# A change to a kernel

A Trainium2 kernel in raw Bass. Each change is traced through the code before it is run; then its result is given, and at the end why.

## The inputs

From the reference program:

~~~python
D_MODEL = 1024
BATCH = 1
SEQ = 1024
DEPTH = 2
GRID_W = 64
CTX_LEN = 256
N_MIXERS = 4
EPS = 1e-6
ROPE_THETA = 10000.0
BLOCK = 128
N_FOURIER_GROUPS = 4
FOURIER_GROUP = D_MODEL // N_FOURIER_GROUPS
CONV_WIDTH = 3
MLA_HEADS = 16
MLA_Q_RANK = 256
MLA_KV_RANK = 128
MLA_NOPE = 128
MLA_ROPE = 64
MLA_V = 128
MLA_SCALE = (MLA_NOPE + MLA_ROPE) ** -0.5
GQA_Q_HEADS = 16
GQA_KV_HEADS = 4
GQA_GROUP = GQA_Q_HEADS // GQA_KV_HEADS
GQA_HEAD_DIM = 64
GQA_SCALE = GQA_HEAD_DIM ** -0.5
WINDOW = 128
N_EXPERTS = 16
N_EXPERT_GROUPS = 4
EXPERTS_PER_GROUP = N_EXPERTS // N_EXPERT_GROUPS
TOP_K = 2
EXPERT_FF = 256
N_FOURIER_LAYERS = (DEPTH + 3) // N_MIXERS
N_CONV_LAYERS = (DEPTH + 2) // N_MIXERS
N_MLA_LAYERS = (DEPTH + 1) // N_MIXERS
N_GQA_LAYERS = DEPTH // N_MIXERS
kernel_name = "hybrid_interleaved_diffusion_backbone"
~~~

The reference program's inputs, by name, type and shape:

~~~text
x: float32 [1, 1024, 1024]
c: float32 [1, 1024]
ctx: float32 [1, 256, 1024]
c_ctx: float32 [1024]
w_ada: float32 [2, 1024, 6144]
b_ada: float32 [2, 6144]
norm_mix: float32 [2, 1024]
norm_ffn: float32 [2, 1024]
fourier_w_out: float32 [1, 1024, 1024]
conv_w_in: float32 [1, 1024, 3072]
conv_w: float32 [1, 3, 1024]
conv_w_out: float32 [1, 1024, 1024]
mla_w_in: float32 [0, 1024, 448]
mla_q_norm: float32 [0, 256]
mla_kv_norm: float32 [0, 128]
mla_w_uq: float32 [0, 256, 3072]
mla_w_ukv: float32 [0, 128, 4096]
mla_q_gain: float32 [0, 192]
mla_k_gain: float32 [0, 192]
mla_w_out: float32 [0, 2048, 1024]
gqa_w_in: float32 [0, 1024, 1536]
gqa_q_gain: float32 [0, 64]
gqa_k_gain: float32 [0, 64]
gqa_sink: float32 [0, 16]
gqa_w_out: float32 [0, 1024, 1024]
router_w: float32 [1024, 16]
router_bias: float32 [16]
moe_w_gate: float32 [2, 16, 1024, 256]
moe_w_up: float32 [2, 16, 1024, 256]
moe_w_down: float32 [2, 16, 256, 1024]
~~~

## The kernel

This version passes the check below. Parts that the changes do not touch are left out, as marked.

~~~python
import numpy as np
from contextlib import ExitStack
import concourse.bass as bass
from concourse import mybir
P = 128
SEQ, D = 1024, 1024
NT = SEQ // P
NC = D // P
BANK = 512
GROUPS, GROUP = 4, 256
EXPERTS, EGROUPS, PER_GROUP, TOP = 16, 4, 4, 2
FF = 256
PAIRS = SEQ * TOP
MAX_SLOTS = (PAIRS + EXPERTS * (P - 1)) // P
ADA = 6 * D
ADA_ROWS = 2
ADA_BLOCK = D * ADA_ROWS // (D // P)
# ... lines 18 to 40 left out
def shape_constants():
# ... lines 42 to 48 left out
    e = np.arange(EXPERTS)
    t[:, C_TRI:C_TRI + EXPERTS ** 2] = (e[None, :] < e[:, None]).reshape(-1)
    t[:, C_STEP:C_STEP + NT] = P * np.arange(NT)
    t[:, C_STEP] = -1
    for m, (first, step) in enumerate(TILES):
# ... lines 54 to 58 left out
def backbone(nc, x, c, w_ada, b_ada, norm_mix, norm_ffn, fourier_w_out, conv_w_in, conv_w, conv_w_out,
# ... lines 60 to 63 left out
    ds = bass.ds
    def sem(name):
        return top.enter_context(nc.semaphore(name))
# ... lines 67 to 74 left out
        def put(self, name, shape, dt=f32):
            t = nc.alloc_sbuf_tensor_at(name, shape, dt, offset=self.at)
            self.at += (width(shape) + 31) // 32 * 32
            return t
# ... lines 79 to 82 left out
    X = keep.put("X", [P, NT, D])
    XS = [keep.put(f"XS{i}", [P, D]) for i in range(2)]
    ROWS = keep.put("ROWS", [P, 4, D])
# ... lines 86 to 88 left out
    RW = keep.put("RW", [P, NC, EXPERTS])
    RB = keep.put("RB", [P, EXPERTS])
# ... lines 91 to 101 left out
    SEID = keep.put("SEID", [P, MAX_SLOTS + 1], i32)
    POSI = keep.put("POSI", [P, TOP, NT], u32)
    ENDI = keep.put("ENDI", [P, EXPERTS], i32)
    SQ = keep.put("SQ", [P, D])
    ada_at = keep.at
    ACC = keep.put("ACC", [P, ADA])
    WA = [keep.put(f"WA{i}", [P, ADA_ROWS, D]) for i in range(2)]
# ... lines 109 to 112 left out
    FAB = r.put("FAB", [P, 2, D])
    FAA = r.put("FAA", [P, 2, D])
    r = Region(fourier_at)
    XN = r.put("XN", [P, NT, D])
    fold_at = r.at
    FB = r.put("FB", [P, 4, D])
    fa_at = r.at
    FA = r.put("FA", [P, 4, D])
    tables_at = r.at
    TB = r.put("TB", [P, N_TABLE])
    ef_at = r.at
    EF = [r.put(f"EF{i}", [P, 2, 2, N_FREQ]) for i in range(2)]
    assert r.at <= base + width(arena.shape) - 32, (r.at - base, width(arena.shape))
    r = Region(fa_at)
    FAAB = r.put("FAAB", [P, D])
    FAAA = r.put("FAAA", [P, D])
    WAE = Region(ef_at).put("WAE", [P, 2, ADA_ROWS, D])
    FT = Region(fourier_at).put("FT", [P, NC, SEQ])
    WF = Region(fold_at).put("WF", [P, NC, D])
    VS = Region(ada_at - width(SQ.shape)).put("VS", [P, 2, N_FOLD])
    ST = Region(ada_at - width(SQ.shape)).put("ST", [EXPERTS, SEQ])
    r = Region(phase)
    RAW = r.put("RAW", [P, 2, 2, NC, FF])
    scratch_at = r.at
    WH = [r.put(f"WH{i}", [P, 2, NC, FF], f32r) for i in range(2)]
    WL = [r.put(f"WL{i}", [P, 2, NC, FF], f32r) for i in range(2)]
    XTL = r.put("XTL", [P, NC, P], f32r)
    SG = r.put("SG", [P, FF])
    assert r.at <= base + width(arena.shape) - 32, (r.at - base, width(arena.shape))
    r = Region(base)
    WDR = r.put("WDR", [P, 2, FF // P, D])
# ... lines 144 to 156 stand in the diff
    H = [r.put(f"H{i}", [P, D]) for i in range(4)]
    HTM = [r.put(f"HTM{i}", [P, NC, P]) for i in range(2)]
    r = Region(scratch_at + 2 * width(WH[0].shape))
    SMALL = r.put("SMALL", [P, 24, NT, EXPERTS])
    TINY = r.put("TINY", [P, 24, 40])
    ROWHOT = r.put("ROWHOT", [P, TOP * NT, P])
    SLOTHOT = r.put("SLOTHOT", [P, TOP * NT, 2, MAX_SLOTS])
    assert r.at <= base + width(arena.shape) - 32, (r.at - base, width(arena.shape))
    r = Region(phase)
    HTH = r.put("HTH", [P, NC, SEQ], f32r)
    HTL = r.put("HTL", [P, NC, SEQ], f32r)
    zt_at = r.at
    ZT = r.put("ZT", [P, NC, SEQ])
    u_at = r.at
    U = r.put("U", [P, SEQ + 2])
    assert r.at <= base + width(arena.shape) - 32, (r.at - base, width(arena.shape))
    NF = Region(u_at).put("NF", [P, D])
    rows_at = base + width(X.shape) + 2 * width(XS[0].shape)
    r = Region(rows_at)
    WINL = [r.put(f"WINL{i}", [P, NC, P], f32r) for i in range(2)]
    WINH = [r.put(f"WINH{i}", [P, NC, P], f32r) for i in range(2)]
    r = Region(rows_at)
    WINR = [r.put(f"WINR{i}", [P, NC, P]) for i in range(2)]
    r = Region(ada_at - width(SQ.shape))
    CB = [r.put(f"CB{i}", [P, BANK]) for i in range(2)]
# ... lines 182 to 185 left out
    XN2 = Region(zt_at).put("XN2", [P, NT, D])
    WOR = Region(phase).put("WOR", [P, NC, D])
    r = Region(phase)
    WOL, WOH = r.put("WOL", [P, NC, D], f32r), r.put("WOH", [P, NC, D], f32r)
    r = Region(ada_at + width(ACC.shape))
    ZH = [r.put(f"ZH{i}", [P, NC, P], f32r) for i in range(2)]
    ZL = [r.put(f"ZL{i}", [P, NC, P], f32r) for i in range(2)]
    PS = top.enter_context(nc.psum_tensor("PS", [P, 8, BANK], f32))
    def bank(i, n=1):
        return PS[:, i:i + n, :].rearrange("p b n -> p (b n)")
    h_dram = [nc.dram_tensor(f"h_dram{i}", [SEQ, D], f32, kind="Internal").ap() for i in range(2)]
    x_dram = [nc.dram_tensor(f"x_dram{i}", [SEQ + P, D], f32, kind="Internal").ap() for i in range(2)]
    consts_in, small_in, c_in, tables_in = sem("consts_in"), sem("small_in"), sem("c_in"), sem("tables_in")
    vectors_in, vectors_tr, warm = sem("vectors_in"), sem("vectors_tr"), sem("warm")
    bias_in, norm_row_in, out_done = (
        sem(n) for n in ("bias_in", "norm_row_in", "out_done"))
    wf_in = [sem(f"wf_in{i}") for i in range(GROUPS)]
    wout_in = [sem(f"wout_in{i}") for i in range(4)]
    x_in = [sem(f"x_in{i}") for i in range(4)]
    res_in = [sem(f"res_in{i}") for i in range(NT)]
    wa_in = [sem(f"wa_in{i}") for i in range(4)]
    win_in = [sem(f"win_in{i}") for i in range(2)]
    h_stored = [sem(f"h_stored{i}") for i in range(4)]
    gathered = [[sem(f"gathered{layer}_{i}") for i in range(2)] for layer in range(2)]
# ... lines 210 to 216 stand in the diff
    (y_added, moe_done, scores_T, pt_scaled, rs_ready, scaled, acc_clear, wa_used, silu_c, sq_done, var_ready, sd_ready, folds, cols_mm, cols_ready, step1_mm, pt_act,
     pt_dve, ef_ready, step2_mm, vs_ready, ft_act, ft_dve, rows_mm, row_evac, y_mm, x_ready, h_ready, h_tr,
     hT_ready, router_mm, scores_tr, mask_ready, rank_mm, hot_ready, table_mm, routed, xt_tr, xt_act, xt_dve,
     gu_mm, silu_g, he_ready, he_tr, yd_mm, yo_ready, xn2_ready, conv_tr, hT_act,
     win_free, wout_high, wout_low, z_high, z_low, win_high, win_low, hT_high, hT_dve, cin_mm, cb_ready, bb_ready, u_ready, z_ready, u_zero) = (
        sem(n) for n in ("y_added moe_done scores_T pt_scaled rs_ready scaled acc_clear wa_used silu_c sq_done var_ready sd_ready folds cols_mm cols_ready step1_mm "
                         "pt_act pt_dve ef_ready step2_mm vs_ready ft_act ft_dve rows_mm row_evac y_mm x_ready "
                         "h_ready h_tr hT_ready router_mm scores_tr mask_ready rank_mm hot_ready table_mm routed "
                         "xt_tr xt_act xt_dve gu_mm silu_g he_ready he_tr yd_mm yo_ready "
                         "xn2_ready conv_tr hT_act win_free wout_high wout_low z_high z_low win_high win_low hT_high hT_dve cin_mm cb_ready bb_ready u_ready z_ready u_zero").split())
    odd_mm, pt_odd_done = sem("odd_mm"), sem("pt_odd_done")
    act_step, dve_step = sem("act_step"), sem("dve_step")
    block = top.enter_context(nc.Block())
    ODD_BANKS = (0, 1, 4, 5)
    PAIR_LOOPS = (MAX_SLOTS - 3) // 2
    PARTS = (1, 2, 0)
    NORMS = ((0, 1, 2, 3), (4, 5), (6,), (7,))
    ADA_MIXER = 2 * D // ADA_BLOCK
    ADA_EARLY = ADA_MIXER // 4
    ADA_LOADS = ADA_EARLY + (N_ADA - ADA_MIXER) // 2
    WA_ALL = [WA[0][:], WA[1][:], WAE[:, 0], WAE[:, 1]]
    ALWAYS = PAIRS // P // 2
    PIECES = 4
    HALF = EXPERTS // 2
    def piece_of(t, i):
        return t[:, :, 2 * i:2 * i + 2, :].rearrange("p j c f -> p j (c f)")
    def down_part(e, f):
        return WDR[:, ds(e & 1, 1), f, :].rearrange("p r n -> p (r n)")
    def raw_piece(e, i):
        return RAW[:, ds(e & 1, 1), :, 2 * i:2 * i + 2, :].rearrange("p r j c f -> p (r j) (c f)")
# ... lines 247 to 250 left out
    def load_ada(sp, layer, piece, pair, par):
        src = w_ada[layer].rearrange("(p k) n -> p k n", k=NC)[:, ADA_ROWS * pair:ADA_ROWS * (pair + 1), ds(piece * D, D)]
# ... lines 253 to 255 left out
    def rows_of(t, layer, m):
        first, step = (m * P, 1) if layer else TILES[m]
        return t[ds(first, P, step=step), :]
# ... lines 259 to 261 left out
    def slots_used(engine):
        return engine.value_load(SEID[0:1, MAX_SLOTS:MAX_SLOTS + 1], min_val=PAIRS // P, max_val=MAX_SLOTS)
    @block.sync
    def _(sp):
# ... lines 266 to 283 left out
        sp.sem_inc(raw_in[1], 32)
        sp.sem_inc(down_in[1], 16)
        def end_of(e):
            return sp.value_load(ENDI[0:1, ds(e, 1)], min_val=1, max_val=MAX_SLOTS)
        def load_gate_up(layer, e, par):
            for j, w in enumerate((moe_w_gate, moe_w_up)):
                src = w[layer].rearrange("e d f -> (e d) f")[ds(e * D, D), :].rearrange("(p c) f -> p c f", p=P)
                sp.dma_start(RAW[:, par, j], src).then_inc(raw_in[par], 16)
        def load_down(layer, e, par):
            src = moe_w_down[layer].rearrange("e f d -> (e f) d")[ds(e * FF, FF), :].rearrange("(f p) d -> p f d", p=P)
            sp.dma_start(WDR[:, par], src).then_inc(down_in[par], 16)
        for layer in range(2):
# ... lines 296 to 307 left out
            def after_down(e):
                sp.wait_ge(yd_mm, end_of(e) + b)
# ... lines 310 to 322 left out
            after_down(EXPERTS - 3)
            load_down(layer, EXPERTS - 1, 1)
            if layer == 0:
                def load_win(j, part, par):
                    src = conv_w_in[0].rearrange("(c p) (s n) -> p c s n", p=P, s=3)[:, :, part, ds(j * P, P)]
# ... lines 328 to 343 left out
                with sp.Fori(1, NC // 2) as i:
                    for k in range(2):
                        for n in range(3):
                            sp.wait_ge(cin_mm, 6 * i + (3 * k + n - 1))
                            sp.sem_inc(win_free, 1)
# ... lines 349 to 362 left out
    def _(pool):
# ... lines 364 to 376 left out
        def scatter(layer, s):
            pool.wait_ge(yo_ready, s + (layer * MAX_SLOTS + 1))
            if s:
                pool.wait_ge(y_scattered[layer], 16 * s)
                pool.sem_inc(y_added, 1)
# ... lines 382 to 389 left out
        for layer in range(2):
# ... lines 391 to 405 left out
            for i in range(PAIR_LOOPS):
# ... lines 407 to 413 left out
                with pool.Else():
                    pool.wait_ge(y_added, 2 * i + (layer * MAX_SLOTS - 1))
                    pool.sem_inc(y_added, 2)
# ... lines 417 to 420 left out
            with pool.Else():
                pool.wait_ge(y_scattered[layer], (used + (used & 1)) * 16)
                pool.sem_inc(y_added, MAX_SLOTS - 2 * PAIR_LOOPS)
            pool.sem_inc(y_added, 1)
            pool.sem_inc(moe_done, 1)
    @block.scalar
    def _(act):
# ... lines 428 to 455 left out
        for t in range(4, NT):
            nc.scalar.activation(XN[:, t, :], XN[:, t, :], ACT.Copy, scale=RS[:, t:t + 1]).then_inc(scaled, 1)
        def pt_odd(dt):
            act.wait_ge(odd_mm, dt + 1)
            nc.scalar.activation(PT[:, dt, :, 0:256], bank(ODD_BANKS[dt % 4]).rearrange("p (s n) -> p s n", s=2),
                                 ACT.Copy).then_inc(pt_odd_done, 1)
        def pt_evac(dt):
            act.wait_ge(step1_mm, dt + 1)
            nc.scalar.activation(PT[:, dt, :, 512:640], bank(3)[:, 0:256].rearrange("p (s n) -> p s n", s=2),
                                 ACT.Copy).then_inc(pt_act, 1)
        def pt_scale(g):
            act.wait_ge(pt_dve, 2 * g + 1)
            nc.scalar.activation(PT[:, 2 * g], PT[:, 2 * g], ACT.Copy,
                                 scale=AC[:, 1, 2 * g:2 * g + 1]).then_inc(pt_scaled, 1)
        def mix_evac(ch):
# ... lines 471 to 474 left out
            nc.scalar.activation(VS[:, ch % 2, :], bank(b + 1)[:, 0:N_FOLD], ACT.Copy).then_inc(vs_ready, 1)
            nc.scalar.activation(FT[:, ch, 768:1024].rearrange("p (b n) -> p b n", b=2), PS[:, b:b + 2, N_FOLD:BANK],
                                 ACT.Copy).then_inc(ft_act, 1)
# ... lines 478 to 499 left out
        for m, (first, step) in enumerate(TILES):
            act.dma_start(X[:, m, :], x_rows[ds(first, P, step=step), :]).then_inc(res_in[m], 16)
        def row_evac_act(n, row, b):
            act.wait_ge(rows_mm, n)
            nc.scalar.activation(row, bank(b, 2), ACT.Copy).then_inc(row_evac, 1)
        row_evac_act(1, G1, 6)
        def tile_high(m):
            if m >= 2:
                act.wait_ge(y_mm, NT + m - 1)
            nc.scalar.activation(ZH[m % 2][:], tile_of(ZT, m), ACT.Copy).then_inc(z_high, 1)
        for layer in range(2):
# ... lines 511 to 515 left out
            def transposed(m):
# ... lines 517 to 519 left out
                nc.scalar.activation(HTM[m % 2][:].rearrange("p c n -> p (c n)"), bank(4, 2),
                                     ACT.Copy).then_inc(hT_ready, 1)
# ... lines 522 to 538 left out
            square_of(6)
            for m in range(2, 6):
                transposed(m)
            root(NORMS[2])
            transposed(6)
            square_of(7)
            root(NORMS[3])
            transposed(7)
            for half in range(2):
                act.wait_ge(router_mm, layer * NT + 4 * half + 4)
                nc.scalar.activation(ST[:, half * BANK:(half + 1) * BANK], bank(6 + half)[0:EXPERTS, :],
                                     ACT.Sigmoid).then_inc(scores_T, 1)
            b = layer * MAX_SLOTS
            def xt_high(s):
                act.wait_ge(xt_tr, s + (b + 1))
                nc.scalar.activation(XTH[:].rearrange("p c n -> p (c n)"), bank(0, 2),
                                     ACT.Copy).then_inc(xt_act, 1)
            def weights_high(s, par, pieces=range(PIECES)):
                e = act.value_load(SEID[0:1, ds(s, 1)], min_val=0, max_val=EXPERTS - 1)
                if 0 in pieces:
                    act.wait_ge(raw_in[0], even_loaded(e, layer, 32))
                    act.wait_ge(raw_in[1], odd_loaded(e, layer, 32))
                for i in pieces:
                    nc.scalar.activation(piece_of(WH[par], i), raw_piece(e, i), ACT.Copy).then_inc(w_high, 1)
# ... lines 563 to 574 stand in the diff
                nc.scalar.activation(SG[:], bank(2)[:, 0:FF], ACT.Silu).then_inc(silu_g, 1)
            def slot(s, par):
                down_high(s - 1)
                weights_high(s + 1, 1 - par, (2, 3))
                gate(s)
                xt_high(s + 1)
                weights_high(s + 2, par, (0, 1))
            def load_ada_block(q, k):
                act.wait_ge(wa_used, 4 * q + (N_ADA + k - 1))
                load_ada(act, 1, q, k, k % 2)
            act.wait_ge(routed, layer + 1)
            used = slots_used(act)
            weights_high(0, 0)
            weights_high(1, 1)
            xt_high(0)
            act.wait_ge(gu_mm, b + 1)
            if layer:
                act.wait_ge(he_ready, b)
            nc.scalar.activation(SG[:], bank(2)[:, 0:FF], ACT.Silu).then_inc(silu_g, 1)
            xt_high(1)
            weights_high(2, 0, (0, 1))
            if layer == 0:
                with act.Fori(0, ADA_MIXER // 4) as q:
                    for k in range(4):
                        slot(4 * q + (1 + k), 1 - k % 2)
                        load_ada_block(q, k)
            with act.Fori(0 if layer else ADA_MIXER // 2, ALWAYS) as i:
                for k in range(2):
                    slot(2 * i + (1 + k), 1 - k)
            with act.Fori(ALWAYS, PAIR_LOOPS) as i:
                with act.If(used > 2 * i):
                    for k in range(2):
# ... lines 607 to 616 stand in the diff
                gate(MAX_SLOTS - 2)
                xt_high(MAX_SLOTS - 1)
                down_high(MAX_SLOTS - 2)
                gate(MAX_SLOTS - 1)
                down_high(MAX_SLOTS - 1)
            with act.Else():
                act.wait_ge(w_high, 2 * PIECES * PAIR_LOOPS + ((b + 3) * PIECES - 2))
                act.sem_inc(silu_g, 2)
# ... lines 625 to 631 stand in the diff
                        act.wait_ge(x_back[m], 16)
                        squares(X[:, m, :], m)
                    root(tiles)
                def high(n, par, loads, used):
                    if used is not None:
                        act.wait_ge(cin_mm, used)
                    act.wait_ge(win_in[par], loads * 16)
                    nc.scalar.activation(WINH[par][:], WINR[par][:], ACT.Copy).then_inc(win_high, 1)
                high(0, 0, 1, None)
                high(1, 1, 1, None)
                for ch in range(NC):
                    act.wait_ge(conv_tr, ch + 1)
                    if ch >= 2:
                        act.wait_ge(hT_dve, ch - 1)
                    nc.scalar.activation(HTF[ch % 2][:], bank(6 - 2 * (ch % 2), 2), ACT.Identity,
                                         scale=AC[:, 1, ch:ch + 1], bias=AC[:, 0, ch:ch + 1]).then_inc(hT_act, 1)
                def c_gate(j):
                    act.wait_ge(cin_mm, 3 * j + 1)
                    act.wait_ge(u_ready, 2 * j)
                    for half in range(2):
                        nc.scalar.activation(CB[half][:], bank(3 * half), ACT.Copy).then_inc(cb_ready, 1)
                def b_gate(j, read):
                    act.wait_ge(cin_mm, 3 * j + 3)
                    if read is not None:
                        act.wait_ge(z_ready, read)
                    for half in range(2):
                        nc.scalar.activation(BB[:, half * BANK:(half + 1) * BANK], bank(3 * half + 2),
                                             ACT.Copy).then_inc(bb_ready, 1)
                act.wait_ge(cin_mm, 1)
                for half in range(2):
                    nc.scalar.activation(CB[half][:], bank(3 * half), ACT.Copy).then_inc(cb_ready, 1)
# ... lines 663 to 686 left out
                for q in range(4):
                    act.wait_ge(wout_in[q], 16)
                    nc.scalar.activation(WOH[:, 2 * q:2 * q + 2, :], WOR[:, 2 * q:2 * q + 2, :],
                                         ACT.Copy).then_inc(wout_high, 1)
    @block.vector
    def _(dve):
        V = nc.vector
# ... lines 694 to 699 left out
        def rstd(tiles=range(NT)):
# ... lines 701 to 705 left out
            V.tensor_scalar(var, SS[:, cols], 1.0 / D, EPS, ALU.mult, ALU.add).then_inc(var_ready, 1)
# ... lines 707 to 714 left out
        for t in range(4):
            dve.wait_ge(scaled, t + 1)
            V.scalar_tensor_tensor(out=FB[:, t, :], in0=XN[:, t, :], scalar=RS[:, t:t + 1], in1=XN[:, t + 4, :],
                                   op0=ALU.mult, op1=ALU.subtract).then_inc(folds, 1)
# ... lines 719 to 722 left out
        V.tensor_tensor(FAB[:], FA[:, 0:2, :], FA[:, 2:4, :], ALU.subtract).then_inc(folds, 1)
        link(V.tensor_tensor(FAA[:], FA[:, 0:2, :], FA[:, 2:4, :], ALU.add))
        dve.wait_ge(folds, 5)
        V.tensor_tensor(FAAB[:], FAA[:, 0, :], FAA[:, 1, :], ALU.subtract).then_inc(folds, 1)
        V.tensor_tensor(FAAA[:], FAA[:, 0, :], FAA[:, 1, :], ALU.add).then_inc(folds, 1)
        def ada_block(layer, piece, pair, par, loads, step_at):
            dst = ACC[:, ds(piece * D, D)]
# ... lines 730 to 765 left out
        link(V.scalar_tensor_tensor(out=AC[:, 1, :], in0=bank(6)[:, NC:2 * NC], scalar=1.0, in1=NM[:, 0, :],
                                    op0=ALU.add, op1=ALU.mult))
# ... lines 768 to 771 left out
        link(V.tensor_tensor(SHS[:, 1, :], pairs[:, 0], pairs[:, 1], ALU.subtract))
# ... lines 773 to 785 left out
        def mix_evac(ch):
# ... lines 787 to 789 left out
            V.tensor_tensor(FT[:, ch, 0:256], u[:, 0:256], v[:, 0:256], ALU.subtract)
            V.tensor_tensor(FT[:, ch, 512:640], u[:, 256:384], v[:, 256:384], ALU.subtract)
# ... lines 792 to 817 left out
        def tile_low(m):
            dve.wait_ge(z_high, m + 1)
            V.tensor_tensor(ZL[m % 2][:], tile_of(ZT, m), ZH[m % 2][:].bitcast(f32), ALU.subtract).then_inc(z_low, 1)
        for layer in range(2):
# ... lines 822 to 892 left out
            link(V.tensor_tensor(biased, scores, RB[:, None, :].to_broadcast([P, NT, EXPERTS]), ALU.add))
# ... lines 894 to 919 left out
            for i, mk in enumerate((m1, m2)):
# ... lines 921 to 933 left out
            counts = tiny(12, EXPERTS)
            link(V.tensor_tensor(counts, before[:, NT - 1, :], total[:, NT - 1, :], ALU.add))
            over = t3(15).rearrange("p m e -> p (m e)").rearrange("p (e j) -> p e j", j=NT)
            link(V.tensor_tensor(over, counts[:, :, None].to_broadcast([P, EXPERTS, NT]),
                                 K[:, None, C_STEP:C_STEP + NT].to_broadcast([P, EXPERTS, NT]), ALU.is_gt))
            n_slots, start, end = tiny(13, EXPERTS), tiny(14, EXPERTS), tiny(15, EXPERTS)
            link(V.tensor_reduce(n_slots, over, X_AXIS, ALU.add))
            lower_e = SMALL[:, 16:18].rearrange("p a m e -> p (a m e)").rearrange("p (e k) -> p e k", k=EXPERTS)
            link(V.tensor_tensor(lower_e, n_slots[:, None, :].to_broadcast([P, EXPERTS, EXPERTS]),
                                 K[:, C_TRI:C_TRI + EXPERTS ** 2].rearrange("p (e k) -> p e k", k=EXPERTS), ALU.mult))
            link(V.tensor_reduce(start, lower_e, X_AXIS, ALU.add))
            link(V.tensor_tensor(end, start, n_slots, ALU.add))
            ended = SMALL[:, 18:23].rearrange("p a m e -> p (a m e)")[:, 0:MAX_SLOTS * EXPERTS].rearrange(
                "p (s e) -> p s e", e=EXPERTS)
            link(V.tensor_tensor(ended, end[:, None, :].to_broadcast([P, MAX_SLOTS, EXPERTS]),
                                 K[:, C_SLOT:C_SLOT + MAX_SLOTS][:, :, None].to_broadcast([P, MAX_SLOTS, EXPERTS]),
                                 ALU.is_le))
            link(V.tensor_reduce(tiny(16, MAX_SLOTS), ended, X_AXIS, ALU.add))
            link(V.tensor_scalar(SEID[:, 0:MAX_SLOTS], tiny(16, MAX_SLOTS), float(EXPERTS - 1), None, ALU.min))
            link(V.tensor_copy(SEID[:, MAX_SLOTS:MAX_SLOTS + 1], end[:, EXPERTS - 1:EXPERTS]))
# ... lines 954 to 956 left out
            link(V.tensor_tensor(posn, posn, start[:, None, :].to_broadcast([P, NT, EXPERTS]), ALU.add))
            for i, mk in enumerate((m1, m2)):
# ... lines 959 to 965 left out
            link(V.tensor_scalar(ROWI, POS, P - 1, None, ALU.bitwise_and))
            slot_f, row_f = tiny(20, TOP * NT), tiny(21, TOP * NT)
            link(V.tensor_copy(slot_f, SLOTI))
            link(V.tensor_copy(row_f, ROWI))
            A = TOP * NT
            V.tensor_tensor(ROWHOT[:], row_f[:, :, None].to_broadcast([P, A, P]),
                            K[:, None, C_ROW:C_ROW + P].to_broadcast([P, A, P]), ALU.is_equal).then_inc(hot_ready, 1)
            link(V.tensor_tensor(SLOTHOT[:, :, 1, :], slot_f[:, :, None].to_broadcast([P, A, MAX_SLOTS]),
                                 K[:, None, C_SLOT:C_SLOT + MAX_SLOTS].to_broadcast([P, A, MAX_SLOTS]), ALU.is_equal))
            for i in range(TOP):
                V.tensor_tensor(SLOTHOT[:, i * NT:(i + 1) * NT, 0, :], SLOTHOT[:, i * NT:(i + 1) * NT, 1, :],
                                K[:, C_TOKEN + n0:C_TOKEN + n0 + NT][:, :, None].to_broadcast([P, NT, MAX_SLOTS]),
                                ALU.mult).then_inc(hot_ready, 1)
            dve.wait_ge(hot_ready, 5 * layer + 3)
            for i in range(TOP):
                V.tensor_tensor(SLOTHOT[:, i * NT:(i + 1) * NT, 1, :], SLOTHOT[:, i * NT:(i + 1) * NT, 1, :],
                                tiny(8 + i, NT)[:, :, None].to_broadcast([P, NT, MAX_SLOTS]),
                                ALU.mult).then_inc(hot_ready, 1)
            dve.wait_ge(table_mm, layer + 1)
            spare = tiny(22, MAX_SLOTS)
            link(V.tensor_scalar(spare, bank(5)[:, 0:MAX_SLOTS], 0.0, K[:, C_SPARE:C_SPARE + 1], ALU.is_equal, ALU.mult))
            link(V.scalar_tensor_tensor(out=TOKI[:], in0=bank(5)[:, 0:MAX_SLOTS], scalar=-1.0, in1=spare,
                                        op0=ALU.add, op1=ALU.add))
            V.tensor_copy(WOF[:], bank(5)[:, MAX_SLOTS:2 * MAX_SLOTS]).then_inc(routed, 1)
# ... lines 990 to 1002 stand in the diff
            def xt_low(s):
                dve.wait_ge(xt_act, s + (b + 1))
                V.tensor_tensor(XTL[:].rearrange("p c n -> p (c n)"), bank(0, 2),
                                XTH[:].rearrange("p c n -> p (c n)").bitcast(f32),
                                ALU.subtract).then_inc(xt_dve, 1)
            def weights_low(s, par, e, pieces=range(PIECES)):
                for i in pieces:
                    dve.wait_ge(w_high, s * PIECES + (b * PIECES + i + 1))
                    V.tensor_tensor(piece_of(WL[par], i), raw_piece(e, i), piece_of(WH[par], i).bitcast(f32),
                                    ALU.subtract).then_inc(w_low, 1)
            def expert_of(s):
                return dve.value_load(SEID[0:1, ds(s, 1)], min_val=0, max_val=EXPERTS - 1)
            def weights_of(s, par):
                weights_low(s, par, expert_of(s))
            def y_evac(s, par, free=True):
                dve.wait_ge(yd_mm, s + (b + 1))
                if free:
                    dve.wait_ge(y_added, s + (b - 1))
                V.scalar_tensor_tensor(out=YO[par][:], in0=bank(4, 2), scalar=WOF[:, ds(s, 1)], in1=G2,
                                       op0=ALU.mult, op1=ALU.mult).then_inc(yo_ready, 1)
            def body(s, par, free=True):
                e0, e1, e2 = expert_of(s - 1), expert_of(s + 1), expert_of(s + 2)
                het_split(s - 1)
                down_low(s - 1, e0)
                weights_low(s + 1, 1 - par, e1, (2, 3))
                gated(s, par)
                xt_low(s + 1)
                weights_low(s + 2, par, e2, (0, 1))
                y_evac(s - 1, 1 - par, free)
            def pair_slot(i, k):
                body(2 * i + (1 + k), 1 - k)
            weights_of(0, 0)
            xt_low(0)
            weights_of(1, 1)
            gated(0, 0)
            xt_low(1)
            weights_low(2, 0, expert_of(2), (0, 1))
            for s in (1, 2):
                body(s, s % 2, free=False)
            used = slots_used(dve)
            if layer == 0:
                dve.wait_ge(bias_in, 32)
            def ada_of(piece, k):
                if layer == 0:
                    ada_block(1, piece, k, k % 2, 2 * piece + (k // 2 + 1 + ADA_LOADS),
                              4 * piece + (k + count[0]))
            def pair_if_used(i):
                with dve.If(used > 2 * i):
                    for k in range(2):
# ... lines 1052 to 1058 stand in the diff
                with dve.Fori(0, ADA_MIXER // 4) as q:
                    for k in range(4):
                        ada_of(q, k)
                        pair_slot(2 * q + (1 + k // 2), k % 2)
                count[0] += ADA_MIXER * (ADA_ROWS - 1)
            with dve.Fori(1 if layer else ADA_MIXER // 2 + 1, ALWAYS) as i:
                for k in range(2):
                    pair_slot(i, k)
            with dve.Fori(ALWAYS, PAIR_LOOPS) as i:
                pair_if_used(i)
            with dve.If(used > 2 * PAIR_LOOPS):
                for s in (MAX_SLOTS - 2, MAX_SLOTS - 1, MAX_SLOTS):
                    e0 = expert_of(s - 1)
                    het_split(s - 1)
                    down_low(s - 1, e0)
                    if s + 1 < MAX_SLOTS:
                        weights_low(s + 1, 1 - s % 2, expert_of(s + 1), (2, 3))
                    if s < MAX_SLOTS:
                        gated(s, s % 2)
                    if s + 1 < MAX_SLOTS:
                        xt_low(s + 1)
# ... lines 1080 to 1086 stand in the diff
                dve.sem_inc(xt_dve, 1)
                dve.sem_inc(yo_ready, 3)
            if layer == 0:
                dve.wait_ge(cols_mm, 2)
                link(V.tensor_copy(AC[:, 0, :], bank(6)[:, 0:NC]))
                V.scalar_tensor_tensor(out=AC[:, 1, :], in0=bank(6)[:, NC:2 * NC], scalar=1.0, in1=NM[:, 1, :],
                                       op0=ALU.add, op1=ALU.mult).then_inc(cols_ready, 1)
                dve.wait_ge(cols_ready, 2)
            if layer == 0:
                for tiles in NORMS:
                    rstd(tiles)
                    for m in tiles:
                        dve.wait_ge(x_back[m], 16)
                        V.tensor_scalar(XN2[:, m, :], X[:, m, :], RS[:, m:m + 1], None, ALU.mult).then_inc(xn2_ready, 1)
                def low(n, par):
                    dve.wait_ge(win_high, n + 1)
                    V.tensor_tensor(WINL[par][:], WINR[par][:], WINH[par][:].bitcast(f32),
                                    ALU.subtract).then_inc(win_low, 1)
                low(0, 0)
                for ch in range(NC):
                    dve.wait_ge(hT_act, ch + 1)
                    V.tensor_copy(HTH[:, ch, :], HTF[ch % 2][:]).then_inc(hT_high, 1)
                    dve.wait_ge(hT_high, ch + 1)
                    V.tensor_tensor(HTL[:, ch, :], HTF[ch % 2][:], HTH[:, ch, :].bitcast(f32),
                                    ALU.subtract).then_inc(hT_dve, 1)
# ... lines 1112 to 1116 left out
                def taps(j):
                    dve.wait_ge(cin_mm, 3 * j + 2)
                    for half in range(2):
                        dve.wait_ge(cb_ready, 2 * j + (half + 1))
                        V.tensor_tensor(U[:, 1 + half * BANK:1 + (half + 1) * BANK], CB[half][:],
# ... lines 1122 to 1124 left out
                    V.tensor_scalar(Z[:], U[:, 1:SEQ + 1], CW[:, 1, ds(j, 1)], None, ALU.mult).then_inc(dve_step, 1)
                    dve.wait_ge(dve_step, at + 1)
                    V.scalar_tensor_tensor(out=Z[:], in0=U[:, 0:SEQ], scalar=CW[:, 0, ds(j, 1)], in1=Z[:],
                                           op0=ALU.mult, op1=ALU.add).then_inc(dve_step, 1)
                    dve.wait_ge(dve_step, at + 2)
                    V.scalar_tensor_tensor(out=Z[:], in0=U[:, 2:SEQ + 2], scalar=CW[:, 2, ds(j, 1)], in1=Z[:],
                                           op0=ALU.mult, op1=ALU.add).then_inc(dve_step, 1)
                def gate(j, piece, half):
# ... lines 1133 to 1135 left out
                    V.tensor_tensor(ZT[:, ds(j, 1), :].rearrange("p a n -> p (a n)"), Z[:], BB[:],
# ... lines 1137 to 1161 left out
                for q in range(4):
                    dve.wait_ge(wout_high, q + 1)
                    V.tensor_tensor(WOL[:, 2 * q:2 * q + 2, :], WOR[:, 2 * q:2 * q + 2, :],
                                    WOH[:, 2 * q:2 * q + 2, :].bitcast(f32), ALU.subtract).then_inc(wout_low, 1)
    @block.tensor
    def _(pe):
        T = nc.tensor
        def columns():
            for j in range(2 * NC):
                ins = T.matmul(bank(6)[:, j:j + 1], ACC[:, j * P:(j + 1) * P], ones[:, 0:1], start=True, stop=True)
            ins.then_inc(cols_mm, 1)
        def row(piece, b):
            for h in range(2):
                ins = T.matmul(bank(b + h), ones, ACC[:, piece * D + h * BANK:piece * D + (h + 1) * BANK],
                               start=True, stop=True)
            ins.then_inc(rows_mm, 1)
        def step1_odd(dt):
# ... lines 1179 to 1181 left out
            for t in range(4):
                if dt == 0:
                    pe.wait_ge(folds, t + 1)
                ins = T.matmul(bank(ODD_BANKS[dt % 4]), FB[:, t, cs], TB[:, t * 512:(t + 1) * 512],
                               start=t == 0, stop=t == 3)
            ins.then_inc(odd_mm, 1)
        def step1(dt):
# ... lines 1189 to 1192 left out
            for t in range(2):
                T.matmul(bank(2)[:, 0:256], FAB[:, t, cs], TB[:, 2048 + t * 256:2304 + t * 256],
                         start=t == 0, stop=t == 1)
            pe.wait_ge(folds, 7)
            T.matmul(bank(2)[:, 256:512], FAAB[:, cs], TB[:, 2560:2816], start=True, stop=True)
            if dt >= 1:
                pe.wait_ge(pt_act, dt)
            T.matmul(bank(3)[:, 0:256], FAAA[:, cs], TB[:, 2816:3072], start=True, stop=True).then_inc(step1_mm, 1)
        def step2(g):
            pe.wait_ge(ef_ready, g + 1)
            for r in range(2):
# ... lines 1204 to 1210 left out
                T.matmul(bank(b)[:, 0:N_FOLD], cos, e[:, 0, 0:N_FOLD], start=True, stop=True)
                for i in range(2):
                    at = N_FOLD + i * P
                    T.matmul(bank(b + i)[:, N_FOLD:BANK], cos, e[:, 0, at:at + P], start=True, stop=False)
                    T.matmul(bank(b + i)[:, N_FOLD:BANK], msin, e[:, 1, at:at + P], start=False, stop=True)
                T.matmul(bank(b + 1)[:, 0:N_FOLD], sin, e[:, 1, 0:N_FOLD], start=True, stop=True).then_inc(step2_mm, 1)
# ... lines 1217 to 1221 left out
        T.transpose(bank(7)[:, 0:5 * NC], VECR[:], ident[0:5 * NC, 0:5 * NC]).then_inc(vectors_tr, 1)
# ... lines 1223 to 1233 left out
        def fourier_out(m):
# ... lines 1235 to 1237 left out
            for ch in range(NC):
                if m == 0 and ch % 2 == 0:
                    pe.wait_ge(wf_in[ch // 2], 16)
                for h in range(2):
                    ins = T.matmul(bank(b + h), FT[:, ch, m * P:(m + 1) * P], WF[:, ch, h * BANK:(h + 1) * BANK],
                                   start=ch == 0, stop=ch == NC - 1)
            ins.then_inc(y_mm, 1)
            if m == 0:
                pe.wait_ge(wa_used, ADA_MIXER + D // ADA_BLOCK)
# ... lines 1247 to 1255 left out
        def conv_out(m):
# ... lines 1257 to 1260 left out
            for ch in range(NC):
                if m == 0 and ch % 2 == 0:
                    pe.wait_ge(wout_low, ch // 2 + 1)
                for i, (z, w) in enumerate(((ZH, WOH), (ZH, WOL), (ZL, WOH))):
                    for h in range(2):
                        ins = T.matmul(bank(b + h), z[m % 2][:, ch, :], w[:, ch, h * BANK:(h + 1) * BANK],
                                       start=ch == 0 and i == 0, stop=ch == NC - 1 and i == 2)
            ins.then_inc(y_mm, 1)
        for layer in range(2):
            n0, b0 = layer * NT, layer * MAX_SLOTS
            mixer_out = conv_out if layer else fourier_out
            def router(m):
                pe.wait_ge(small_in, 32)
                pe.wait_ge(hT_ready, n0 + m + 1)
                for ch in range(NC):
                    ins = T.matmul(bank(6, 2)[0:EXPERTS, m * P:(m + 1) * P], RW[:, ch, :], HTM[m % 2][:, ch, :],
                                   start=ch == 0, stop=ch == NC - 1)
                ins.then_inc(router_mm, 1)
            def hidden_transposed(m):
# ... lines 1280 to 1284 left out
                for ch in range(NC):
                    ins = T.transpose(bank(4, 2)[:, ch * P:(ch + 1) * P], H[m % 4][:, ch * P:(ch + 1) * P], ident)
# ... lines 1287 to 1299 left out
            for half in range(2):
                pe.wait_ge(scores_T, 2 * layer + half + 1)
                for m in range(4 * half, 4 * half + 4):
                    ins = T.transpose(bank(4)[:, m * EXPERTS:(m + 1) * EXPERTS], ST[:, m * P:(m + 1) * P],
                                      ident[0:EXPERTS, 0:EXPERTS])
            ins.then_inc(scores_tr, 1)
            both = SMALL[:, 9].rearrange("p m e -> p (m e)")
            pe.wait_ge(mask_ready, layer + 1)
            T.matmul(bank(0)[:, 0:P], lower, both, start=True, stop=True)
            T.matmul(bank(0)[:, P:2 * P], ones, both, start=True, stop=True).then_inc(rank_mm, 1)
            pe.wait_ge(hot_ready, 5 * (layer + 1))
            for a in range(TOP * NT):
                ins = T.matmul(bank(5)[:, 0:2 * MAX_SLOTS], ROWHOT[:, a, :], SLOTHOT[:, a].rearrange("p k s -> p (k s)"),
                               start=a == 0, stop=a == TOP * NT - 1)
            ins.then_inc(table_mm, 1)
            def transposes(s, par, nth):
                pe.wait_ge(gathered[layer][par], nth * 16)
                for ch in range(NC):
                    ins = T.transpose(bank(0, 2)[:, ch * P:(ch + 1) * P], XG[par][:, ch * P:(ch + 1) * P], ident)
                ins.then_inc(xt_tr, 1)
            def gate_up(s, par):
                pe.wait_ge(xt_act, s + (b0 + 1))
                pe.wait_ge(xt_dve, s + (b0 + 1))
                for ch in range(NC):
                    if ch % 2 == 0:
                        pe.wait_ge(w_low, s * PIECES + (b0 * PIECES + ch // 2 + 1))
                    for i, (x, w) in enumerate(((XTH, WH), (XTH, WL), (XTL, WH))):
                        ins = T.matmul(bank(2), x[:, ch, :], w[par][:, :, ch, :],
                                       start=ch == 0 and i == 0, stop=ch == NC - 1 and i == 2)
                ins.then_inc(gu_mm, 1)
            def hidden_transposes(s, par):
# ... lines 1331 to 1348 stand in the diff
                    gate_up(s, par)
# ... lines 1350 to 1365 stand in the diff
                slot(2 * i + 2, 0, i + 2)
            used = slots_used(pe)
            with pe.Fori(ALWAYS, PAIR_LOOPS) as i:
                with pe.If(used > 2 * i):
                    slot(2 * i + 1, 1, i + 2)
                    slot(2 * i + 2, 0, i + 2)
                with pe.Else():
                    pe.wait_ge(yd_mm, 2 * i + b0)
                    for sig in (xt_tr, gu_mm, he_tr, yd_mm):
                        pe.sem_inc(sig, 2)
            n = PAIR_LOOPS
            with pe.If(used > 2 * n):
                slot(MAX_SLOTS - 2, 1, n + 2)
                slot(MAX_SLOTS - 1, 0, 0, more=False)
                slot(MAX_SLOTS, 1, 0, more=False, last=True)
            with pe.Else():
                pe.wait_ge(yd_mm, 2 * n + b0)
                pe.sem_inc(xt_tr, 1)
                pe.sem_inc(gu_mm, 2)
                pe.sem_inc(he_tr, 3)
                pe.sem_inc(yd_mm, 3)
            if layer == 0:
                pe.wait_ge(wa_used, N_ADA + ADA_MIXER)
# ... lines 1389 to 1391 left out
                def conv_transposes(ch):
                    if ch >= 2:
                        pe.wait_ge(hT_act, ch - 1)
                    for m in range(NT):
                        ins = T.transpose(bank(6 - 2 * (ch % 2), 2)[:, m * P:(m + 1) * P],
# ... lines 1397 to 1400 left out
                def cin(n, par, idx, read):
# ... lines 1402 to 1404 left out
                    for ch in range(NC):
                        if isinstance(n, int) and n == 0:
                            pe.wait_ge(hT_dve, ch + 1)
                        for half in range(2):
                            b, cols = 3 * half + idx, slice(half * BANK, (half + 1) * BANK)
                            T.matmul(bank(b), WINH[par][:, ch, :], HTH[:, ch, cols], start=ch == 0, stop=False)
                            T.matmul(bank(b), WINH[par][:, ch, :], HTL[:, ch, cols], start=False, stop=False)
                        for half in range(2):
                            b, cols = 3 * half + idx, slice(half * BANK, (half + 1) * BANK)
                            ins = T.matmul(bank(b), WINL[par][:, ch, :], HTH[:, ch, cols], start=False,
# ... lines 1415 to 1437 left out
def kernel(**inputs):
# ... lines 1439 to 1449 left out
    out = nc.dram_tensor("out_0_dram", (1, SEQ, D), _mybir.dt.float32, kind="ExternalOutput").ap()
# ... lines 1451 to 1453 left out
~~~

## The check

Each version is built for the chip and then run in the instruction-level simulator with its race detector on. The run must end, and the outputs must be finite and agree with the reference within bounds. A version can fail by a data race, a semaphore race, a deadlock, NaN or inf, wrong values, a read of memory that it has not written, or a refusal by the build. The simulator fills memory that was never written with NaN and refuses most reads of bytes that still belong to an earlier tile.

## Change 1, to the kernel above

~~~diff
--- before.py
+++ after.py
@@ -144,13 +144,14 @@
     XG = [r.put(f"XG{i}", [P, D]) for i in range(2)]
     YO = [r.put(f"YO{i}", [P, D]) for i in range(2)]
     XTH = r.put("XTH", [P, NC, P], f32r)
-    WDH = r.put("WDH", [P, FF // P, D], f32r)
-    WDL = r.put("WDL", [P, FF // P, D], f32r)
+    WDH = r.put("WDH", [P, D], f32r)
+    WDL = r.put("WDL", [P, D], f32r)
     assert r.at <= base + width(X.shape) + 2 * width(XS[0].shape) + 3 * D * 4
     r = Region(ada_at - width(SQ.shape))
     HE = [r.put(f"HE{i}", [P, FF]) for i in range(2)]
-    HETH = r.put("HETH", [P, FF // P, P], f32r)
-    HETL = r.put("HETL", [P, FF // P, P], f32r)
+    HETH = r.put("HETH", [P, P], f32r)
+    HETL = r.put("HETL", [P, P], f32r)
+    HETF = r.put("HETF", [P, P])
     assert r.at <= ada_at
     NF0 = Region(tables_at).put("NF0", [P, D])
     r = Region(ada_at)
@@ -210,7 +211,7 @@
     raw_in = [sem(f"raw_in{i}") for i in range(2)]
     down_in = [sem(f"down_in{i}") for i in range(2)]
     w_high, w_low, het_high, het_low = sem("w_high"), sem("w_low"), sem("het_high"), sem("het_low")
-    wd_high, wd_low = sem("wd_high"), [sem(f"wd_low{f}") for f in range(FF // P)]
+    wd_high, wd_low, het_full = sem("wd_high"), sem("wd_low"), sem("het_full")
     x_stored = [sem(f"x_stored{i}") for i in range(2)]
     y_scattered = [sem(f"y_scattered{i}") for i in range(2)]
     x_back = [sem(f"x_back{i}") for i in range(NT)]
@@ -563,12 +564,12 @@
             def down_high(s):
                 e = act.value_load(SEID[0:1, ds(s, 1)], min_val=0, max_val=EXPERTS - 1)
                 act.wait_ge(he_tr, s + (b + 1))
-                nc.scalar.activation(HETH[:].rearrange("p f n -> p (f n)"), bank(3)[:, 0:FF], ACT.Copy).then_inc(het_high, 1)
+                nc.scalar.activation(HETH[:], bank(3)[:, 0:P], ACT.Copy).then_inc(het_high, 1)
+                nc.scalar.activation(HETF[:], bank(3)[:, P:2 * P], ACT.Copy).then_inc(het_full, 1)
                 act.wait_ge(yd_mm, s + b)
                 act.wait_ge(down_in[0], even_loaded(e, layer, 16))
                 act.wait_ge(down_in[1], odd_loaded(e, layer, 16))
-                for f in range(FF // P):
-                    nc.scalar.activation(WDH[:, f], down_part(e, f), ACT.Copy).then_inc(wd_high, 1)
+                nc.scalar.activation(WDH[:], down_part(e, 0), ACT.Copy).then_inc(wd_high, 1)
             def gate(s):
                 act.wait_ge(gu_mm, s + (b + 1))
                 act.wait_ge(he_ready, s + b)
@@ -607,10 +608,10 @@
                         slot(2 * i + (1 + k), 1 - k)
                 with act.Else():
                     act.wait_ge(w_high, 2 * PIECES * i + ((b + 3) * PIECES - 2))
-                    for sig in (silu_g, xt_act, het_high):
+                    for sig in (silu_g, xt_act, het_high, het_full):
                         act.sem_inc(sig, 2)
                     act.sem_inc(w_high, 2 * PIECES)
-                    act.sem_inc(wd_high, 2 * (FF // P))
+                    act.sem_inc(wd_high, 2)
             with act.If(used > 2 * PAIR_LOOPS):
                 down_high(MAX_SLOTS - 3)
                 weights_high(MAX_SLOTS - 1, 0, (2, 3))
@@ -625,7 +626,8 @@
                 act.sem_inc(xt_act, 1)
                 act.sem_inc(w_high, 2)
                 act.sem_inc(het_high, 3)
-                act.sem_inc(wd_high, 3 * (FF // P))
+                act.sem_inc(wd_high, 3)
+                act.sem_inc(het_full, 3)
             if layer == 0:
                 for tiles in NORMS:
                     for m in tiles:
@@ -990,13 +992,10 @@
             b = layer * MAX_SLOTS
             def het_split(s):
                 dve.wait_ge(het_high, s + (b + 1))
-                V.tensor_tensor(HETL[:].rearrange("p f n -> p (f n)"), bank(3)[:, 0:FF],
-                                HETH[:].rearrange("p f n -> p (f n)").bitcast(f32), ALU.subtract).then_inc(het_low, 1)
+                V.tensor_tensor(HETL[:], bank(3)[:, 0:P], HETH[:].bitcast(f32), ALU.subtract).then_inc(het_low, 1)
             def down_low(s, e):
-                for f in range(FF // P):
-                    dve.wait_ge(wd_high, s * (FF // P) + (b * (FF // P) + f + 1))
-                    V.tensor_tensor(WDL[:, f], down_part(e, f), WDH[:, f].bitcast(f32),
-                                    ALU.subtract).then_inc(wd_low[f], 1)
+                dve.wait_ge(wd_high, s + (b + 1))
+                V.tensor_tensor(WDL[:], down_part(e, 0), WDH[:].bitcast(f32), ALU.subtract).then_inc(wd_low, 1)
             def gated(s, par):
                 dve.wait_ge(silu_g, s + (b + 1))
                 V.tensor_tensor(HE[par][:], SG[:], bank(2)[:, FF:2 * FF], ALU.mult).then_inc(he_ready, 1)
@@ -1052,7 +1051,7 @@
                         pair_slot(i, k)
                 with dve.Else():
                     dve.wait_ge(yo_ready, 2 * i + b)
-                    for sig in (het_low, he_ready, xt_dve, yo_ready, *wd_low):
+                    for sig in (het_low, he_ready, xt_dve, yo_ready, wd_low):
                         dve.sem_inc(sig, 2)
                     dve.sem_inc(w_low, 2 * PIECES)
             if layer == 0:
@@ -1080,7 +1079,7 @@
                     y_evac(s - 1, 1 - s % 2)
             with dve.Else():
                 dve.wait_ge(yo_ready, 2 * PAIR_LOOPS + b)
-                for sig in (het_low, *wd_low):
+                for sig in (het_low, wd_low):
                     dve.sem_inc(sig, 3)
                 dve.sem_inc(w_low, 2)
                 dve.sem_inc(he_ready, 2)
@@ -1331,18 +1330,22 @@
                 for f in range(FF // P):
                     ins = T.transpose(bank(3)[:, f * P:(f + 1) * P], HE[par][:, f * P:(f + 1) * P], ident)
                 ins.then_inc(he_tr, 1)
-            def down(s):
+            def down(s, e):
+                pe.wait_ge(het_full, s + (b0 + 1))
+                W = WDR[:, ds(e & 1, 1), 1, :].rearrange("p r n -> p (r n)")
+                for h in range(2):
+                    T.matmul(bank(4 + h), HETF[:], W[:, h * BANK:(h + 1) * BANK], start=True, stop=False)
                 pe.wait_ge(het_high, s + (b0 + 1))
                 pe.wait_ge(het_low, s + (b0 + 1))
-                last = FF // P - 1
-                for f in range(FF // P):
-                    pe.wait_ge(wd_low[f], s + (b0 + 1))
-                    for i, (x, w) in enumerate(((HETH, WDH), (HETH, WDL), (HETL, WDH))):
-                        for h in range(2):
-                            ins = T.matmul(bank(4 + h), x[:, f, :], w[:, f, h * BANK:(h + 1) * BANK],
-                                           start=f == 0 and i == 0, stop=f == last and i == 2)
+                pe.wait_ge(wd_low, s + (b0 + 1))
+                for i, (x, w) in enumerate(((HETH, WDH), (HETH, WDL), (HETL, WDH))):
+                    for h in range(2):
+                        ins = T.matmul(bank(4 + h), x[:], w[:, h * BANK:(h + 1) * BANK], start=False, stop=i == 2)
                 ins.then_inc(yd_mm, 1)
+            def expert_of(s):
+                return pe.value_load(SEID[0:1, ds(s, 1)], min_val=0, max_val=EXPERTS - 1)
             def slot(s, par, next_nth, more=True, last=False):
+                e = expert_of(s - 1)
                 pe.wait_ge(he_ready, s + b0)
                 hidden_transposes(s - 1, 1 - par)
                 if not last:
@@ -1350,16 +1353,17 @@
                 if more:
                     transposes(s + 1, 1 - par, next_nth)
                 pe.wait_ge(yo_ready, s + (b0 - 1))
-                down(s - 1)
+                down(s - 1, e)
             pe.wait_ge(routed, layer + 1)
             transposes(0, 0, 1)
             gate_up(0, 0)
             transposes(1, 1, 1)
+            e = expert_of(0)
             pe.wait_ge(he_ready, 1 + b0)
             hidden_transposes(0, 0)
             gate_up(1, 1)
             transposes(2, 0, 2)
-            down(0)
+            down(0, e)
             slot(2, 0, 2)
             with pe.Fori(1, ALWAYS) as i:
                 slot(2 * i + 1, 1, i + 2)
~~~

### Trace

1. The hunks, in order.
   - Layout: `WDH`, `WDL` become [P, D]; `HETH`, `HETL` become [P, P]; a plain f32 `HETF` [P, P] is added in the `SQ` area.
   - Semaphores: `wd_low` becomes one semaphore instead of a list; `het_full` is new.
   - ACT `down_high`: two copies out of bank 3, columns 0:128 to `HETH` (`het_high`) and columns 128:256 to `HETF` (`het_full`); one `WDH` copy instead of two.
   - ACT Else branches: `het_full` +2 or +3, `wd_high` +2 or +3.
   - DVE `het_split` and `down_low`: first half only; `wd_high` target is s + b + 1.
   - DVE Else branches: `wd_low` is a single name.
   - PE `down(s, e)`: two matmuls of `HETF` with `WDR[e & 1, 1]` into banks 4 and 5, then six f32r matmuls. PE loads e from `SEID`.
   - PE `slot` and prologue: `expert_of` and the extra argument.

2. Layout. The second region starts at `ada_at - width(SQ.shape)` and must end by `ada_at`, so 4096 bytes are available. `HE` takes 2 x 1024 = 2048, and `HETH`, `HETL`, `HETF` take 512 each, for 3584 in all. The assert holds. `WDH` and `WDL` shrink from 8192 to 4096 bytes each, so the earlier assert holds too.

3. Semaphore counts. `MAX_SLOTS` = (2048 + 16·127)//128 = 31 and `PAIR_LOOPS` = 14. Each `down_high(s)` now gives one each of `het_high`, `het_full` and `wd_high`. A skipped pair adds 2 to each; a skipped tail (slots 28, 29, 30) adds 3 to each. The layer total is 31 for each, so in layer 1 b = 31 fits the targets. `wd_low` gets one per `down_low`, +2 in the pair Else and +3 in the tail Else, also 31. `het_full` has only ACT as producer and only PE as waiter. The counts close.

4. Can this deadlock? For slot 0, PE issues `hidden_transposes(0, 0)`, then `gate_up(1, 1)`, `transposes(2, 0, 2)` and `down(0, e)`. ACT `down_high(0)` needs `he_tr` >= 1, `yd_mm` >= 0 and the down load. DVE needs `het_high` and `wd_high`. PE then needs `het_full`, `het_high`, `het_low` and `wd_low`, all >= 1. No producer needs `yd_mm` = 1 first. For slot 5, ACT needs `yd_mm` >= 5, given by `down(4)`. No cycle is added; this closes.

5. Is `HETF` overwritten while PE reads it? ACT writes `HETF` for slot s after `act.wait_ge(he_tr, s + (b + 1))`. PE issues `down(s-1)` before `hidden_transposes(s)`, and the Trainium skill's TensorE page says matmuls start and complete in program order. `he_tr` for s therefore implies the slot s-1 reads are over. For s = 1, `he_tr` = 2 follows `down(0)`. Closed by that wait.

6. Is `SEID` ready for the PE loads? In the prologue `expert_of(0)` follows `pe.wait_ge(routed, layer + 1)`, and the DVE writes of `SEID` precede the `routed` increment. `slot(s)` reads index s-1, at most 30. Layer 1 rewrites `SEID` after routing results that PE itself produces later in its stream. Closed.

7. Accumulation. The first two matmuls have `start=True`, one in each of banks 4 and 5. The six others have `start=False`, with stop at i == 2. The sum is HETF·W1 plus the three split products for half 0, which is the wanted product. Before `down(s-1)`, `pe.wait_ge(yo_ready, s + (b0 - 1))` frees banks 4 and 5 from the previous `y_evac`. Operands pair f32 with f32 and f32r with f32r. Nothing wrong in the arithmetic.

8. Who orders the `WDR` bytes before the new PE read? `W = WDR[:, ds(e & 1, 1), 1, :]` is written by `sp.dma_start(WDR[:, par], src).then_inc(down_in[par], 16)`. PE waits before its first matmul: `he_ready`, `yo_ready`, and `het_full` >= s + b0 + 1. In ACT, the copy that gives `het_full` comes before `act.wait_ge(down_in[0], ...)` and `act.wait_ge(down_in[1], ...)`. So `het_full` does not carry `down_in`. Only `wd_low` does (`down_in` to `wd_high` to `wd_low`), and `pe.wait_ge(wd_low, ...)` stands after the `HETF` matmuls.

9. Could an earlier wait carry it? For slot 0, e = `SEID[0]`, no earlier `down_high` has run. The gate/up path is ordered through `raw_in`, which counts other DMAs. The Trainium skill's DMA page says nothing orders DMAs across the 16 engines and that only the full completion semaphore shows data landed. For a later slot of the same expert, the previous `wd_low` carries the load. At the first slot of each new expert it does not: `down_low(s-1)` proves only the previous expert's load, in the other parity half. When expert e+2 reuses e's half, SP issues the load after `yd_mm`, and PE can read before it lands. Some SP lines are left out, but no printed PE-side wait conveys `down_in` for the new expert. This is an unordered DMA write against a PE read of SBUF.

10. Is the opposite direction safe? `after_down(e)` waits for `yd_mm`, raised by the last matmul of `down`, which follows the `WDR` reads in order. That closes.

11. Bank 3 between ACT and DVE. ACT's first copy gives `het_high`; its second copy then reads `bank(3)[:, P:2 * P]`. DVE `het_split` waits only for `het_high`, then reads `bank(3)[:, 0:P]`. The columns differ, but bank and partitions are the same. The Trainium skill's PSUM page says ScalarE read against VectorE read in one bank x quadrant collides, disjoint columns included. Before the change, one ACT read finished before DVE began. Now nothing orders the second ACT read against the DVE read, in every slot from slot 0. This is a bank conflict in the making.

12. Is bank 3 rewritten too early? `hidden_transposes(s)` follows `down(s-1)`, which waited for `het_full`, `het_high` and `het_low`. Both readers are done, so this closes.

13. Ranking. The bank 3 overlap is met first, right after `he_tr` of slot 0: ACT's second read starts just as DVE is released. The `WDR` read follows in the same slot and can be unordered at a new expert. Both are access races; counts, space and arithmetic hold. Stale weights could also give wrong values, but the unordered accesses come before any comparison. The forecast is a data race.

Verdict before the run: it fails with a data race (chance of passing: 4 in 100).

### Result

The version failed with a data race.

~~~text
PsumBankConflict: PSUM bank conflict (core 0): DVE READ(PS) and the earlier Activation READ(PS) both use PSUM bank 3, partitions 0-31, and nothing orders them: the earlier instruction is Activation instruction #106 and engine DVE is only synchronized with Activation instructions through #105.
Prior Instruction I-1902 : ACT Activation out=[dt.float32@HETF_112_set:[[128, 128], [1, 128]]] in=[dt.float32@PS_set+1664:[[4096, 128], [1, 128]], 0, 1, 0] func=ActivationFunctionType.Copy  update:S[het_full]++1
Current Instruction I-4931 : DVE TensorTensor wait:S[het_high]>=1 out=[dt.float32r@HETL_111_set:[[128, 128], [1, 128]]] in=[dt.float32@PS_set+1536:[[4096, 128], [1, 128]], dt.float32@HETH_110_set:[[128, 128], [1, 128]]] op=AluOpType.subtract  update:S[het_low]++1
~~~

## Trying a fix

Step 11: Activation #106 (I-1902) is the `HETF` copy, while `het_high` from #105 releases DVE's I-4931 on bank 3. The later copy must give `het_high`. The unordered `WDR` read of steps 8 and 9 is mended too, through `wd_high`, which carries `down_in`.

~~~diff
--- before.py
+++ after.py
@@ -565,6 +565,6 @@
                 e = act.value_load(SEID[0:1, ds(s, 1)], min_val=0, max_val=EXPERTS - 1)
                 act.wait_ge(he_tr, s + (b + 1))
+                nc.scalar.activation(HETF[:], bank(3)[:, P:2 * P], ACT.Copy).then_inc(het_full, 1)
                 nc.scalar.activation(HETH[:], bank(3)[:, 0:P], ACT.Copy).then_inc(het_high, 1)
-                nc.scalar.activation(HETF[:], bank(3)[:, P:2 * P], ACT.Copy).then_inc(het_full, 1)
                 act.wait_ge(yd_mm, s + b)
                 act.wait_ge(down_in[0], even_loaded(e, layer, 16))
@@ -1333,4 +1333,5 @@
             def down(s, e):
                 pe.wait_ge(het_full, s + (b0 + 1))
+                pe.wait_ge(wd_high, s + (b0 + 1))
                 W = WDR[:, ds(e & 1, 1), 1, :].rearrange("p r n -> p (r n)")
                 for h in range(2):
~~~

With `HETF` copied first, `het_high` covers both ACT reads of bank 3. The `wd_high` wait follows the ACT waits on `down_in`, as DVE's own `WDR` read already relies on. It needs only `yd_mm` from the preceding `down`, so no cycle appears, and ACT alone raises it, 31 times a layer. Space and totals stay unchanged. The remaining risk is PE's new `SEID` loads or a fault in left-out lines. Chance of passing: 85 in 100.

The patched version passed the check.

The run confirms that both edits together pass; neither ran alone, and the patched version was not run on a chip. The patch cures the bank 3 fault and orders PE's `WDR` read. It gives up overlap: `het_split` now waits out the `HETF` copy, and the `HETF` matmuls the `WDH` copy. Besides `yd_mm` from the preceding `down`, `wd_high` needs `he_tr` and both `down_in` waits. `down` already needed these through `het_full` and `wd_low`, so no cycle is added.

## Why change 1 failed

The deciding rule, from the Trainium skill's PSUM page, is per bank and quadrant, not per address: two engines may not access it together. Before the change one ACT copy read all of `bank(3)[:, 0:FF]` ahead of `het_high`, so no ACT read of that transpose remained when DVE began.

The skill measured ScalarE-read against VectorE-read, disjoint columns included, as `PSUM_COLLISION` with mostly wrong data. A chip is exposed whenever the reads overlap.

The trace in hindsight. Step 11 decided the result. Recounted: 31 slots, 14 pair loops, 3584 of 4096 bytes, 28 + 3 = 31 increments per layer.

The failing run settles step 11 only. The second fault, steps 8 and 9, was never shown by a run of its own. The patched version orders that read through the `wd_high` wait, since ACT raises `wd_high` after both `down_in` waits; the counts of those waits come from `even_loaded` and `odd_loaded`, whose lines are left out. Step 9 rested partly on left-out SP lines for when loads are issued, as it said.

To carry over. When one PSUM evacuation is split into two copies with separate semaphores, check that another engine's access to the same bank and quadrant is ordered against both copies, even at disjoint columns. When one engine makes both copies, a wait for the later one is enough, as with `het_high` in the patch. When an operand is newly read raw from a DMA buffer, check that the reader's wait carries the load's semaphore.
